# A change to a kernel

A Trainium2 kernel in raw Bass. Each change is traced through the code before it is run; then its result is given, and at the end why.

## The inputs

From the reference program:

~~~python
D_MODEL = 1024
BATCH = 1
SEQ = 256
DEPTH = 1
CHUNK = 64
Q_BLOCK = 128
A_HEADS = 8
A_HEAD_DIM = D_MODEL // 16
A_WIDTH = A_HEADS * A_HEAD_DIM
POOL_WINDOWS = (2, 4, 8, 16)
POOL_GROUPS = len(POOL_WINDOWS)
POOL_WIDTH = D_MODEL // 4
POOL_GROUP_DIM = POOL_WIDTH // POOL_GROUPS
CONV_WIDTH = D_MODEL // 4
CONV_K = 3
N_BRANCH = 3
MIX_WIDTH = A_WIDTH + POOL_WIDTH + CONV_WIDTH
D_FF = 4 * D_MODEL
RMS_EPS = 1e-6
NEG_INF = -1e30
IN_COLS = 3 * A_WIDTH + A_HEADS + POOL_WIDTH + 3 * CONV_WIDTH + N_BRANCH * D_MODEL
MIX_WIDTH_2 = D_MODEL
HEAD_DIM = 64
A_WIDTH_2 = D_MODEL // 4
B_WIDTH = D_MODEL // 2
C_WIDTH = D_MODEL // 4
A_HEADS_2 = A_WIDTH_2 // HEAD_DIM
B_HEADS = B_WIDTH // HEAD_DIM
C_GROUPS = C_WIDTH // HEAD_DIM
IN_COLS_2 = 2 * A_WIDTH_2 + 3 * B_WIDTH + 2 * C_WIDTH
CHUNK_2 = 128
MOBA_BLOCK = 256
MOBA_TOPK = 3
Q_BLK = 64
CONV_WIDTH_2 = 31
MEM_LEN = 256
X_HEADS = 4
X_HEAD_DIM = D_MODEL // X_HEADS
D_FF_2 = 4 * D_MODEL
EPS = 1e-6
def setup_inputs(seed=0):
    out = dict(first_inputs(seed))
    for name, value in second_inputs(seed + 1).items():
        if name != "x":
            out[name + "_2"] = value
    return out
def setup_inputs(seed=0):
    import zlib
    import numpy as np
    out = dict(_drawn_inputs(seed))
    spreads = {}
    factors = {'g_mix_post': 2.904,
     'g_ff_pre': 2.889,
     'g_ff_post': 3.222,
     'b_f': 64.0,
     'pool_scale': 2.904,
     'gate_ln_g_2': 14.076,
     'gate_ln_b_2': 35.165,
     'b_s_2': 25.903,
     'b_dw_2': 3.026,
     'conv_gn_b_2': 20.365,
     'conv_gn_g_2': 4.137,
     'post_ffn_g_2': 2.732}
    for name, (base, spread) in spreads.items():
        noise = np.random.default_rng([zlib.crc32(name.encode()), seed]).standard_normal(out[name].shape)
        drawn = base * np.exp(spread * noise) if base else spread * noise
        out[name] = __import__('jax').numpy.asarray(drawn.astype(out[name].dtype))
    for name, factor in factors.items():
        out[name] = (out[name] * factor).astype(out[name].dtype)
    return out
~~~

## The kernel

This version passes the check below. Parts that the changes do not touch are left out, as marked.

~~~python
from contextlib import ExitStack
import numpy as np
import concourse.bass as bass
import concourse.mybir as mybir
from concourse.alu_op_type import AluOpType as ALU
F32 = mybir.dt.float32
F32R = mybir.dt.float32r
ACT = mybir.ActivationFunctionType
AX = mybir.AxisListType
P = 128
D = 1024
S = 256
NT = S // P
KD = D // P
UK = 2
UN = 512
RING = 4
NEG = -1e30
EPS = 1e-6
NH, DH = 8, 64
XD = 256
WINDOWS = (2, 4, 8, 16)
TAPS3, TAPS31 = 3, 31
FF_STEPS = 8
# ... lines 25 to 30 stand in the diff
           ("conv_gn_g_2", 2), ("conv_gn_b_2", 2), ("gate_ln_g_2", 2), ("gate_ln_b_2", 2))
COL_AT = dict(zip([n for n, _ in COLUMNS], np.cumsum([0] + [k for _, k in COLUMNS]).tolist()))
N_COLS = sum(k for _, k in COLUMNS)
G_MEM, G_MIX, B_ADA, G_FF, G_MIX2, G_X2, G_FF2 = (COL_AT[n] for n in (
    "mem_g_2", "g_mix_pre", "b_ada", "g_ff_pre", "pre_mix_g_2", "pre_x_g_2", "pre_ffn_g_2"))
# ... lines 36 to 51 left out
ADA_FIRST, ADA_LATE, ADA_UNITS, ADA_RING, ADA_UNIT = 16, 40, 48, 6, 20
# ... lines 53 to 87 left out
    for c0 in (2048, 512, 1024):
# ... lines 89 to 97 left out
def ada_source(t, a):
    w = t["w_ada"][0]
    if a < ADA_FIRST:
        rows = w[bass.ds((a % RING) * UK * P, UK * P)]
# ... lines 102 to 114 left out
    def at(self, n):
        return self.sem, self.base + n
# ... lines 117 to 154 left out
        self.taken = shared.stage("hidden_taken", 2 * FF_STEPS - 2)
# ... lines 156 to 164 left out
class Signals:
    def __init__(self, new):
# ... lines 167 to 169 left out
        self.ada_used = new("ada_used")
        self.act_own, self.dve_own, self.pool_own = new("act_own"), new("dve_own"), new("pool_own")
        self.mem_in = new("mem_in")
# ... lines 173 to 179 stand in the diff
        self.ident_ok, self.upper_ok, self.mask_ok, self.dist_ok, self.consts_ok, self.wsT_ok, self.pad_zero = (
            new("ident_ok"), new("upper_f32_ok"), new("mask_ok"), new("dist_ok"), new("consts_ok"), new("wsT_ok"),
# ... lines 182 to 200 left out
        self.q_out, self.k_out = new("q_out"), new("k_out")
# ... lines 202 to 208 stand in the diff
        self.mixers_ps, self.mixers_hi, self.mixers_br = new("mixers_ps"), new("mixers_hi"), new("mixers_br")
        self.gates_out = new("gates_out")
        self.ff_shift_ps, self.ff_shift = new("ff_shift_ps"), new("ff_shift")
        self.merged_two = new("merged_two")
# ... lines 213 to 219 stand in the diff
        self.gate_var, self.gate_rstd, self.v_normed = new("gate_var"), new("gate_rstd"), new("gate_v_normed")
# ... lines 221 to 232 left out
class Memory:
    def __init__(self, nc, ctx):
        def sb(name, shape, dt=F32):
            return ctx.enter_context(nc.sbuf_tensor(name, [P] + shape, dt))
# ... lines 237 to 239 left out
        with nc.sbuf_tensor("ada_ring", [P, 2, UK, UN], F32) as ada_raw, nc.sbuf_tensor("ada_acc", [P, 4, UN], F32) as acc:
# ... lines 241 to 244 left out
        with nc.sbuf_tensor("h_f32", [P, KD, S], F32) as h_f32:
# ... lines 246 to 251 left out
        with nc.sbuf_tensor("mem_k", [P, KD, S], F32) as mem_k:
# ... lines 253 to 257 left out
        self.ada_late = self.qT[:, :, :].rearrange("p a s -> p (a s)")
        self.kT = sb("k_T", [4, S])
        self.v_tok = sb("v_tok", [NT, NH * DH])
        mix = self.mix = sb("mix", [KD, S])
# ... lines 262 to 268 stand in the diff
        self.mask = sb("mask", [S])
        self.dist = sb("neg_dist", [S])
        self.blockmean = sb("block_mean", [P])
        self.cols = sb("vector_columns", [N_COLS])
        self.half = sb("minus_half", [KD])
        self.adacol = sb("ada_cols", [32])
# ... lines 275 to 291 left out
        self.banks = ctx.enter_context(nc.psum_tensor("bank", [P, 8, UN], F32))
        self.bank = [self.banks[:, b, :] for b in range(8)]
# ... lines 294 to 324 left out
    def slot(self, u):
# ... lines 326 to 348 left out
    def then(self, ins):
        self.mark(ins)
        self.wait()
def parts():
    return [(e, tt, c0, c1) for e in range(2) for tt, (c0, c1) in enumerate(CUTS)]
def sp_program(nc, t, out, m, s):
# ... lines 355 to 361 left out
    def load_ada(a):
        slot = ada_slot(a)
# ... lines 364 to 367 left out
        dst = m.ada_raw[slot]
        for i, src in enumerate(ada_source(t, a)):
# ... lines 370 to 399 left out
def act_program(nc, t, m, s):
    act = nc.scalar
    own = Own(act, s.act_own)
    bank, cols, stat, mix, gates = m.bank, m.cols, m.stat, m.mix, m.gates
# ... lines 404 to 412 left out
    def square_sum(turn, tt, src, junk=m.junk):
# ... lines 414 to 419 left out
    def gain_hi(turn, gain, dst, pairs=range(KD // 2), ps=m.chunk_ps, single=None):
# ... lines 421 to 433 left out
        for dst, done in ((m.h_hi, turn.hi), (m.h_f32, turn.made)):
# ... lines 435 to 447 left out
    def load_row(dst, name, sem, c0=0):
        act.dma_start(dst, t[name][0:1, c0:c0 + D].broadcast_to([P, D])).then_inc(sem, DMA)
# ... lines 450 to 461 left out
        for e, tt, c0, c1 in parts():
# ... lines 463 to 469 left out
        for e, tt, c0, c1 in parts():
# ... lines 471 to 479 left out
    act.dma_start(cols[:, :], t["columns"]).then_inc(s.cols_in, DMA)
    act.wait_ge(s.cols_in, DMA)
    act.activation(m.silu_c[:, :], cols[:, 0:KD], ACT.Silu).then_inc(s.silu_ok, 1)
    for tt in range(NT):
        act.wait_ge(s.x_in[tt], DMA)
# ... lines 485 to 516 left out
    after(14)
    act.wait_ge(s.fl_neg, 1)
# ... lines 519 to 526 stand in the diff
            if step == at + 1:
                exponentials(s.att1, g, m.soft1[g])
# ... lines 529 to 539 left out
    for c in range(6):
        for j in range(RING):
# ... lines 542 to 559 left out
            if i == 13:
                act.wait_ge(s.mixers_ps, 1)
                act.wait_ge(s.conv_ok, 1)
                act.activation(m.br_hi[:, 4, :], bank[7][:, 0:S], ACT.Copy, scale=cols[:, C_POOL:C_POOL + 1])
                act.activation(m.br_hi[:, 5, :], bank[7][:, S:2 * S], ACT.Copy,
# ... lines 565 to 574 stand in the diff
            act.copy(two(m.h_hi, 4 * n + 2 * i), m.merged_ps(n, i)).then_inc(s.merged_hi, 1)
    for j in range(2 * RING):
        after(BRANCH + j)
        if j < NT:
            if j == 0:
                act.wait_ge(s.mem_in, DMA)
# ... lines 581 to 598 left out
    act.wait_ge(s.ff_cols, 2)
# ... lines 600 to 612 left out
    def feed_forward(f, post, beside=None):
# ... lines 614 to 647 left out
        for i in range(FF_STEPS - 1):
            last = i == FF_STEPS - 2
# ... lines 650 to 693 left out
    for u0, dst, sem, b0 in ((Q2, m.qT, s.q2_out, 2), (K2, m.kT, s.k2_out, 0)):
# ... lines 695 to 705 left out
        if step in (1, 2, 8, 9):
            g = (1, 2, 8, 9).index(step)
            exponentials(a, g, m.soft2[g])
        if step in (2, 3):
            normalize(a, step - 2, m.soft2[step - 2])
        if step in (4, 5, 13):
# ... lines 712 to 722 left out
        if step in (13, 15):
# ... lines 724 to 828 left out
    def tile_gain(tt, b):
        act.wait_ge(s.tile_turned, 2 * tt + b + 1)
        for k in range(4 * b, 4 * b + 4):
            act.activation(m.h_hi[:, k, tt * P:tt * P + P], m.tile_ps(tt, k), ACT.Copy,
                           scale=cols[:, G_FF2 + k:G_FF2 + k + 1]).then_inc(s.tile_hi, 1)
# ... lines 834 to 840 left out
def dve_program(nc, m, s):
    dve = nc.vector
    own = Own(dve, s.dve_own)
    bank, cols, stat, mix, gates = m.bank, m.cols, m.stat, m.mix, m.gates
# ... lines 845 to 851 left out
    def ada():
# ... lines 853 to 859 left out
        acc = m.ada_acc[:, at:at + n, :].rearrange("p a n -> p (a n)") if a < ADA_LATE else m.ada_late
        slot, loads = ada_slot(a), ada_loads(a)
        w = m.ada_raw[slot][:, k, :] if n == 1 else m.ada_raw[slot].rearrange("p k n -> p (k n)")
        if k == 0:
            dve.wait_ge(s.ada_in[slot], loads * DMA)
        if kc == 0:
# ... lines 866 to 872 stand in the diff
                dve.wait_ge(s.ada_used, a)
            else:
                own.wait()
            ins = dve.scalar_tensor_tensor(out=acc, in0=w, scalar=m.silu_c[:, kc:kc + 1], in1=acc, op0=ALU.mult,
                                           op1=ALU.add)
        if k == 0 and n == 1 and a != ADA_DIRECT[0]:
            own.mark(ins)
        else:
            ins.then_inc(s.ada_used, 1)
# ... lines 882 to 893 left out
    def gain_lo(turn, gain, dst_hi, dst_lo, pairs=range(KD // 2), ps=m.chunk_ps, single=None):
# ... lines 895 to 900 left out
    def shifted(turn, gain, shift, k):
        if k % 2 == 0:
            dve.wait_ge(*turn.hi.at(k + 2))
        dve.tensor_scalar(m.h_f32[:, k, :], m.chunk_ps(k), gain[:, k:k + 1], shift[:, k:k + 1], ALU.mult,
                          ALU.add).then_inc(turn.made.sem, 1)
# ... lines 906 to 912 left out
    def take_half(u_end, b, dst, sem):
        dve.wait_ge(s.used, u_end)
        dve.tensor_copy(dst, bank[b][:, :]).then_inc(sem, 1)
    def take_lo(hi_done, b0, hi, dst, sem, n=0):
        for i in range(2):
            dve.wait_ge(hi_done, n + i + 1)
            dve.tensor_tensor(pair(dst, 2 * i), bank[b0 + i][:, :], as_f32(pair(hi, 2 * i)), ALU.subtract).then_inc(sem, 1)
# ... lines 920 to 942 stand in the diff
        if factor is None:
            ins = dve.tensor_tensor(m.norm[:, tt, cs], bank[b][:, :], row[:, cs], ALU.mult)
        else:
            ins = dve.scalar_tensor_tensor(out=m.norm[:, tt, cs], in0=bank[b][:, :], scalar=factor[:, tt:tt + 1],
                                           in1=row[:, cs], op0=ALU.mult, op1=ALU.mult)
        ins.then_inc(post.scaled.sem, 1)
    def post_add(post, tt, width):
        dve.wait_ge(*post.scaled.at(post.nth(1, tt)))
        dve.wait_ge(*post.rstd.at(tt + 1))
        for n in range(D // width):
            cs = slice(n * width, n * width + width)
            dve.scalar_tensor_tensor(out=m.x[:, tt, cs], in0=m.norm[:, tt, cs], scalar=stat[:, 28 + tt:29 + tt],
                                     in1=m.x[:, tt, cs], op0=ALU.mult, op1=ALU.add).then_inc(post.x.sem, 1)
    def take_scores(a, g, b0, b1, soft, forget):
        dve.wait_ge(*a.scores.at(g + 1))
        mx, negmx, _ = m.pair_stats(g)
        for e, tt, c0, c1 in parts():
            src = bank[b1 if e else b0][:, c0:c1]
# ... lines 961 to 971 left out
        for e, tt, c0, c1 in parts():
# ... lines 973 to 985 left out
    def split_to_branch(src, tile, n, done):
        ks = slice(tile, tile + n)
        own.then(dve.tensor_copy(m.br_hi[:, ks, :], src))
        dve.tensor_tensor(m.br_lo[:, ks, :], src, as_f32(m.br_hi[:, ks, :]), ALU.subtract).then_inc(done, 1)
# ... lines 990 to 1062 left out
        ins = dve.tensor_tensor(m.fl[:, tt, :], bank[4][:, tt * NH:tt * NH + NH], m.bf_row[:, :], ALU.add)
# ... lines 1064 to 1077 left out
    def attention1(step):
        if step == 1:
            rows = slice(0, 2 * NH)
            dve.wait_ge(s.cum_ps, 1)
            dve.wait_ge(s.consts_ok, 1)
# ... lines 1083 to 1085 left out
            dve.scalar_tensor_tensor(out=m.key_sums[rows, :], in0=as_f32(m.key_round[rows, :]),
                                     scalar=m.low_rows[rows, :], in1=bank[7][rows, 0:S], op0=ALU.mult,
                                     op1=ALU.add).then_inc(s.key_sums, 1)
            dve.wait_ge(s.cum_out, 1)
            dve.wait_ge(s.mask_ok, 1)
        for g, at in enumerate(ATT1_AT):
# ... lines 1092 to 1096 left out
        for g, at in enumerate(ATT1_AT):
# ... lines 1098 to 1104 left out
    for c in range(6):
        for j in range(RING):
            i = RING * c + j
# ... lines 1108 to 1117 stand in the diff
                    ins = dve.scalar_tensor_tensor(out=m.br_lo[:, 4 + tile, :], in0=bank[7][:, tile * S:tile * S + S],
                                                   scalar=cols[:, C_POOL + tile:C_POOL + tile + 1],
# ... lines 1120 to 1130 left out
    for n in range(2):
        for br, (units, banks) in enumerate(zip(((0, 1), (2,), (3,)), BRANCH_BANKS[n])):
            for j in units:
                u = BRANCH + RING * n + j
                if j == units[-1]:
# ... lines 1136 to 1141 left out
                    for i in range(2 if br else 0):
# ... lines 1143 to 1145 left out
                        acc = pair(m.h_f32, 4 * n + 2 * i)
                        dve.tensor_tensor(acc, acc, pair(gates, KD * br + 4 * n + 2 * i),
                                          ALU.add).then_inc(s.merged_sum if br == 2 else s.merged_two, 1)
                after(u)
                if n and j == 1:
                    merged_lo(0)
    for j in range(RING):
# ... lines 1153 to 1164 stand in the diff
    after(OUT + RING)
    after(OUT + RING + 1)
    scale_rows(s.ff1t, 0, m.x)
    post_scale(s.post1, 1, 1, OUT_BANKS[1][1], m.rows[:, 0, :])
    post_add(s.post1, 1, D)
# ... lines 1170 to 1172 left out
    dve.wait_ge(s.ff_cols, 2)
# ... lines 1174 to 1183 left out
    dve.wait_ge(s.small_in, SMALL_LOADS * DMA)
    for tile in range(2):
        row = m.bs_row[:, tile, :]
        ins = dve.scalar_tensor_tensor(out=row, in0=bank[3][:, tile * P:tile * P + P],
# ... lines 1188 to 1195 stand in the diff
                for i in range(2):
                    dve.wait_ge(*f.out.at(2 * j + i + 1))
                    h = m.hid[:, 2 * i:2 * i + 2, :]
                    dve.tensor_tensor(h, h, m.banks[:, banks[i]:banks[i] + 2, 0:S],
                                      ALU.add).then_inc(f.taken.sem, 1)
            for i in range(2):
                dve.wait_ge(*(f.taken.at(2 * j + i - 1) if j else f.out.at(i + 1)))
# ... lines 1203 to 1230 left out
        for i in range(FF_STEPS - 1):
            last = i == FF_STEPS - 2
# ... lines 1233 to 1239 left out
            for q in range(RING):
                after(u + RING + q)
                if beside:
                    beside(i, q)
            if not last:
# ... lines 1245 to 1250 stand in the diff
                    for tt in range(NT):
                        post_scale(post, n, tt, 4 + 2 * n + tt, row)
# ... lines 1253 to 1279 left out
    def conv_taps(n):
        for _ in range(n):
            k, tile = taps[0] // 2, taps[0] % 2
            taps[0] += 1
            done = (s.taps0, s.taps1)[tile]
# ... lines 1285 to 1289 left out
            else:
                dve.wait_ge(done, k)
                ins = dve.scalar_tensor_tensor(out=m.conv_y2[:, tile, :], in0=m.pad_u[:, tile, k:k + S], scalar=w,
                                               in1=m.conv_y2[:, tile, :], op0=ALU.mult, op1=ALU.add)
            ins.then_inc(done, 1)
# ... lines 1295 to 1329 left out
        if step in (0, 1, 6, 7):
            g = (0, 1, 6, 7).index(step)
            take_scores(a, g, pair_bank(g), pair_bank(g) + 1, m.soft2[g], False)
        if step in (2, 3, 9, 10):
# ... lines 1334 to 1341 left out
        if step in (13, 15):
# ... lines 1343 to 1423 left out
        if step in (6, 7):
# ... lines 1425 to 1460 left out
def pool_program(nc, t, m, s):
    pool = nc.gpsimd
    own = Own(pool, s.pool_own)
    stat, mix, gates, cols = m.stat, m.mix, m.gates, m.cols
# ... lines 1465 to 1472 left out
        ins = rstd(stat[:, tt:tt + 1], stat[:, 2 + tt:3 + tt], stat[:, 4 + tt:5 + tt], D)
# ... lines 1474 to 1478 left out
    def norm_both(turn):
        pool.wait_ge(*turn.squares.at(NT))
        rstd(stat[:, 0:2], stat[:, 2:4], m.r_token, D).then_inc(turn.rstd.sem, 1)
# ... lines 1482 to 1486 left out
    def post_rstd(post, tt, c=1.0 / D):
        pool.wait_ge(*post.squares.at(post.nth(1, tt)))
        dst = stat[:, 28 + tt:29 + tt]
        own.then(pool.tensor_scalar(stat[:, 26 + tt:27 + tt], stat[:, 21 + 2 * tt:22 + 2 * tt], c,
                                    stat[:, 24 + tt:25 + tt], ALU.mult, ALU.add))
        ins = pool.tensor_tensor(dst, stat[:, 26 + tt:27 + tt], m.half[:, 0:1], ALU.pow)
# ... lines 1493 to 1500 left out
    then_sem(pool.affine_select(out=m.ident[:, :], in_=m.ident[:, :], compare_op=ALU.not_equal, fill=1.0, base=0,
                                pattern=[[-1, P]], channel_multiplier=1), s.ident_ok, 1)
    own.then(pool.memset(m.half[:, :], -0.5))
    then_sem(pool.memset(m.ones[:, :], 1.0), s.ones_ok, 1)
    norm_rows(s.xm)
    def load_small(dst, src):
        pool.dma_start(dst, src).then_inc(s.small_in, DMA)
# ... lines 1508 to 1515 left out
    then_sem(pool.affine_select(out=m.dist[:, :], in_=m.dist[:, :], compare_op=ALU.is_ge, fill=NEG, base=P,
# ... lines 1517 to 1522 stand in the diff
    own.then(pool.memset(m.blockmean[0:64, 0:64], 1.0 / 64))
# ... lines 1524 to 1531 left out
    then_sem(pool.memset(m.pad_u[:, :, :], 0.0), s.consts_ok, 1)
    pool.wait_ge(s.used, 3 * RING - 1)
    fl_at = 3 * NH * DH
    pool.dma_start(m.w_fl[:, :, :], t["w_in"][0][:, fl_at:fl_at + NH].rearrange("(k p) n -> p k n",
                                                                                p=P)).then_inc(s.fl_in, DMA)
    pool.dma_start(m.bf_row[:, :], t["b_f"][0:1, :].broadcast_to([P, NH])).then_inc(s.fl_in, DMA)
# ... lines 1538 to 1540 left out
    for g in range(4):
        c = 64 * (g % 2)
        pool.dma_start(m.wpool[c:c + 64, g // 2, c:c + 64], t["w_pool"][0][g]).then_inc(s.wpool_in, DMA)
    pool.wait_ge(s.small_in, SMALL_LOADS * DMA)
# ... lines 1545 to 1549 left out
    for tile in range(2):
# ... lines 1551 to 1553 left out
        src = m.pad_u[:, tile, 0:padw + S]
        bufs = (m.win_a, m.win_b)
        for step in range(2 * tile + 2):
            shift = 2 ** step
            rows = slice(64, P) if step == 2 * tile + 1 else slice(0, P)
            dst = bufs[step % 2]
# ... lines 1560 to 1563 left out
            src = dst
        for rows, buf in ((slice(0, 64), low), (slice(64, P), src)):
# ... lines 1566 to 1608 left out
def pe_program(nc, m, s):
    pe = nc.tensor
    bank, mix = m.bank, m.mix
    free = {}
    def claim(*banks):
        for b in banks:
            if b in free:
                pe.wait_ge(*free.pop(b))
# ... lines 1617 to 1622 left out
        slot = m.slot(u)
# ... lines 1624 to 1638 left out
    def lead_tokens(u, k0, x_hi, x_lo, outs, first, last, turn, claims):
        pe.wait_ge(s.hi_done, u + 1)
        slot = m.slot(u)
        for k in range(UK):
# ... lines 1643 to 1650 left out
            for tt in reversed(range(NT)):
                tok = slice(tt * P, tt * P + P)
                pe.matmul(outs[tt], x_hi[:, k0 + k, tok], m.lo[:, slot, k, :], start=False, stop=False,
                          skip_group_check=True)
# ... lines 1655 to 1661 left out
    def split_features(u, j, x_hi, x_lo, b0, beside=None):
        pe.wait_ge(s.hi_done, u + 1)
        slot = m.slot(u)
# ... lines 1665 to 1676 left out
    def unit_features(u, k0, x_hi, x_lo, banks, first, last, tiles=4, beside=None):
        pe.wait_ge(s.lo_done, u + 1)
        slot = m.slot(u)
# ... lines 1680 to 1688 left out
    def unit_both(u, k0, x_both, tops, first, last):
        pe.wait_ge(s.lo_done, u + 1)
        slot = m.slot(u)
# ... lines 1692 to 1699 left out
    def unit_tokens(u, k0, x_hi, x_lo, outs, first, last, cols=slice(0, UN), start_first=True, beside=None,
                    tiles=range(NT)):
        pe.wait_ge(s.lo_done, u + 1)
        slot = m.slot(u)
# ... lines 1704 to 1721 left out
    def features(u, j, x_hi, x_lo, b0, beside=None):
        unit_features(u, UK * j, x_hi, x_lo, (b0, b0 + 1), j == 0, j == RING - 1, beside=beside).then_inc(s.used, 1)
    def leading(u, j, x_hi, x_lo, b0, turn):
        lead_features(u, UK * j, x_hi, x_lo, (b0, b0 + 1), j == 0, j == RING - 1, turn).then_inc(s.used, 1)
    def tokens(u, k0, x_hi, x_lo, b0, first, last, beside=None):
        unit_tokens(u, k0, x_hi, x_lo, (bank[b0][:, :], bank[b0 + 1][:, :]), (first,) * NT,
                    (last,) * NT, beside=beside).then_inc(s.used, 1)
# ... lines 1729 to 1731 left out
    def transposes(turn, src, tt, chunks, ps=m.chunk_ps):
# ... lines 1733 to 1745 left out
    def turn_x(turn, post):
        claim(4, 5, 6, 7)
        for tt in range(NT):
# ... lines 1749 to 1768 stand in the diff
        for j in range(RING):
            if n == 0:
                features(u + j, j, m.memT_hi, m.memT_lo, b0, beside=beside if j == RING - 1 else None)
            else:
                tokens(u + j, UK * j, m.memT_hi, m.memT_lo, b0, j == 0, j == RING - 1)
            if j == RING - 1:
                done, c = (s.mem_keys, 1) if n == 0 else (s.mem_values, 2 * n - 4)
# ... lines 1776 to 1783 left out
    pe.wait_ge(s.x_in[0], DMA)
# ... lines 1785 to 1791 left out
    def norm_columns(q, b):
        claim(b)
        pe.wait_ge(s.ada_used, RING * q + RING)
        ada_columns(q, 1, b).then_inc(s.mix_cols_ps, 1)
        free[b] = s.mix_cols, 2 * q + 1
    def next_columns(q):
        def beside(i):
# ... lines 1799 to 1801 left out
    def forget_logits(i):
        if i == 0:
            claim(4)
            pe.wait_ge(s.fl_in, 2 * DMA)
# ... lines 1806 to 1812 left out
    def cumulative():
# ... lines 1814 to 1821 left out
        rows = slice(0, 2 * NH)
# ... lines 1823 to 1825 left out
        free[6], free[7] = (s.cum_out, 1), (s.key_sums, 1)
    def first_sums(b, chunk, w, rhs, first, last):
        for i in range(2):
            c = (2 * i + chunk) * P
            mm = pe.matmul(bank[b][:, i * P:i * P + P], w[:, c:c + P], rhs, start=first and i == 0, stop=last,
                           skip_group_check=True)
# ... lines 1832 to 1840 left out
    for b, chunk, done in ((6, 0, s.first_cols_ps), (0, 1, s.mix_cols_ps)):
        first_sums(b, chunk, m.ada_acc[:, 0, :], m.ones[:, :], False, True).then_inc(done, 1)
    free[0], free[6] = (s.mix_cols, 1), (s.first_cols, 1)
    run_up(1)
    for q in range(RING):
        for j, i in enumerate(FIRST_SLABS):
# ... lines 1847 to 1854 left out
            else:
                beside = None
                if j == RING - 1:
                    beside = next_columns(q + 1) if q < RING - 1 else forget_logits
# ... lines 1859 to 1861 left out
    free[5] = s.v_sum, 4
    free[2] = free[3] = s.k_out, 2
    free[6] = free[7] = s.mixA_out, 2
    def scores(a, g, banks, forget=False):
        for e, tt, c0, c1 in parts():
            rows = slice(64 * e, 64 * e + 64)
# ... lines 1868 to 1873 left out
        free[banks[0]] = free[banks[1]] = a.logits.at(g + 1)
    def add_sums(a, g, banks, i):
        e, tt, c0, c1 = parts()[i]
        head = 2 * g + e
        mm = pe.matmul(bank[banks[e]][:, c0:c1], m.pick[:, head:head + 1].to_broadcast([P, P]),
                       m.key_sums[:, 0:c1 - c0], start=False, stop=True, skip_group_check=True)
# ... lines 1880 to 1888 left out
        free[banks[0]] = free[banks[1]] = a.probT.at(g + 1)
# ... lines 1890 to 1900 left out
        free[b] = a.br.at(g + 1)
    def beside1(step):
        here = ATT1_AT.index(step) if step in ATT1_AT else None
        turn = ATT1_AT.index(step - 5) if step - 5 in ATT1_AT else None
        turned = ATT1_AT.index(step - 6) if step - 6 in ATT1_AT else None
        if here is None and turn is None and turned is None:
            return None
        def beside(i):
            if i == 0 and turned is not None:
                if turned == 0:
                    pe.wait_ge(s.v_sum, 4)
                attend(s.att1, turned, 6, m.turned1[turned])
            if i == 1 and turn is not None:
                turn_prob(s.att1, turn, (6, 7), m.soft1[turn])
            if here is None:
                return
            if i == 0:
                claim(4, 5)
                if here == 0:
                    pe.wait_ge(s.q_out, 2)
                    pe.wait_ge(s.k_out, 2)
                    pe.wait_ge(s.key_sums, 1)
                    pe.wait_ge(s.pick_ok, 1)
                scores(s.att1, here, (4, 5), True)
# ... lines 1925 to 1946 stand in the diff
    claim(0, 1)
    for j in range(RING):
        features(MIX_B + j, j, m.h_hi, m.h_lo, 0, beside=beside1(j))
        attention1(j)
    free[0] = free[1] = s.mixB_out, 2
    for c in range(6):
        b0 = 2 * ((c + 1) % 2)
        claim(b0, b0 + 1)
# ... lines 1955 to 1966 stand in the diff
                pe.wait_ge(s.wpool_in, 4 * DMA)
# ... lines 1968 to 1999 left out
    def turn_last(i):
        if i == 1:
            turn_merged(1, 1)
    claim(*OUT_BANKS[0])
# ... lines 2004 to 2010 stand in the diff
            claim(2 * j + 2, 2 * j + 3)
# ... lines 2012 to 2022 left out
                mm.then_inc(s.post1.ahead.sem, 1)
# ... lines 2024 to 2034 stand in the diff
            for k in range(4 * n, 4 * n + 4):
                ins = pe.transpose(m.tile_ps(tt, k), m.x[:, tt, k * P:k * P + P], m.ident[:, :])
            ins.then_inc(s.tile_turned, 1)
        def product(tt, k, x, w, start=False, stop=False):
            return pe.matmul(bank[tt][:, :], x[:, k, tt * P:tt * P + P], w[:, m.slot(u0 + k // UK), k % UK, :], start=start,
                             stop=stop, skip_group_check=True)
        def rounded(tt, chunks, w):
            pe.wait_ge(s.hi_done if w is m.hi else s.lo_done, u0 + chunks[0] // UK + 1)
# ... lines 2043 to 2061 left out
        free[4] = free[5] = s.tile_lo, KD
        free[6] = free[7] = s.tile_lo, 2 * KD
# ... lines 2064 to 2081 left out
    def feed_forward(f, t, post, beside=None):
        def second_slab(step, tile0):
            pe.wait_ge(*f.made.at(step + 1))
            for q in range(RING):
                if step == 0 and q == 2:
                    pe.wait_ge(*f.taken.at(2))
# ... lines 2088 to 2108 left out
        for i in range(FF_STEPS - 1):
            if i:
                claim(0, 1, 2, 3)
                pe.wait_ge(*f.taken.at(2 * i))
# ... lines 2113 to 2121 left out
        else:
            pe.wait_ge(*f.made.at(FF_STEPS))
# ... lines 2124 to 2128 left out
                    elif q % 2:
                        mm.then_inc(post.ahead.sem, 1)
# ... lines 2131 to 2137 stand in the diff
            pe.wait_ge(*s.mem.lo.at(KD))
        tall_features(MEM_KE + tt, tt, m.memT_hi, m.memT_lo, 2)
# ... lines 2140 to 2148 left out
        free[3] = s.gate_rows, 1
# ... lines 2150 to 2163 left out
    memory_slab(MEM_K0, 0, 2, beside=turn_in2)
# ... lines 2165 to 2167 left out
    free[0], free[1] = (s.glu, 1), (s.glu_sig, 1)
# ... lines 2169 to 2171 left out
    free[2] = free[3] = s.q2_out, 2
# ... lines 2173 to 2175 left out
    free[0] = free[1] = s.k2_out, 2
# ... lines 2177 to 2188 left out
    def gate_mix():
# ... lines 2190 to 2192 left out
        for h in range(4):
            for tt in range(NT):
                c0 = (h // 2) * S + tt * P
# ... lines 2196 to 2198 left out
        free[2] = s.gate_mixed, 1
# ... lines 2200 to 2213 left out
        free[5] = s.conv_var, 1
# ... lines 2215 to 2224 left out
        free[5] = s.conv_scaled, 1
    def follow(step):
        if step in (0, 1, 6, 7):
# ... lines 2228 to 2232 left out
        if step in (4, 5, 11, 13):
            turn2((4, 5, 11, 13).index(step))
        if step in (13, 15):
# ... lines 2236 to 2252 left out
        first, last = j == 0, j == RING - 1
# ... lines 2254 to 2296 left out
        free[b] = s.cross.exp.at(h + 1)
    def cross_turn(h):
        claim(6)
        pe.wait_ge(*s.cross.prob.at(h + 1))
        for kt in range(NT):
            for tt in range(NT):
                c0 = kt * S + tt * P
                ins = pe.transpose(bank[6][:, c0:c0 + P], m.cross_prob[h][:, tt, kt * P:kt * P + P], m.ident[:, :])
        ins.then_inc(s.cross.turned.sem, 1)
        free[6] = s.cross.probT.at(h + 1)
# ... lines 2307 to 2315 left out
        free[7] = s.cross.br.at(h + 1)
# ... lines 2317 to 2331 left out
    for c in range(2):
        b0 = 2 - 2 * c
# ... lines 2334 to 2375 left out
def kernel(**inputs):
# ... lines 2377 to 2380 left out
    for name in _INS:
        a = np.ascontiguousarray(inputs[name])
        arrays[f"in_{name}"] = a
        aps[name] = nc.dram_tensor(f"in_{name}", a.shape, mybir.dt.from_np(a.dtype), kind="ExternalInput").ap()
# ... lines 2385 to 2390 stand in the diff
        aps[name] = nc.dram_tensor(f"in_{name}", a.shape, F32, kind="ExternalInput").ap()
# ... lines 2392 to 2394 left out
~~~

## The check

Each version is built for the chip and then run in the instruction-level simulator with its race detector on. The run must end, and the outputs must be finite and agree with the reference within bounds. A version can fail by a data race, a semaphore race, a deadlock, NaN or inf, wrong values, a read of memory that it has not written, or a refusal by the build. The simulator fills memory that was never written with NaN and refuses most reads of bytes that still belong to an earlier tile.

## Change 1, to the kernel above

~~~diff
--- before.py
+++ after.py
@@ -25,6 +25,10 @@
 FF_LEAD, FF_NEXT, FF_BANKS = (0,), (2, 6), (0, 2)
 CUTS = ((0, P), (P, P + S))
 DMA = 16
+BLOCK = 32
+FOLD_BANK = 3
+GATE_M, FF_SHIFT, FF_SCALE, GATE_F = range(4)
+ROWS = (("b_ada", 2), ("g_mix_post", 0), ("b_ada", 5), ("g_ff_post", 0))
 SMALL_LOADS = 5
 COLUMNS = (("c", 8), ("mem_g_2", 8), ("g_mix_pre", 8), ("b_ada", 48), ("g_ff_pre", 8), ("pre_mix_g_2", 8),
            ("pre_x_g_2", 8), ("pre_ffn_g_2", 8), ("w_dw_2", 62), ("conv_w", 6), ("pool_scale", 2), ("b_dw_2", 2),
@@ -173,7 +177,8 @@
         self.cols_in, self.small_in, self.wpool_in = new("cols_in"), new("small_in"), new("w_pool_in")
         self.fl_in = new("forget_weights_in")
         self.x_in = [new("x_in0"), new("x_in1")]
-        self.mix_rows_in, self.ff_rows_in = new("mix_rows_in"), new("ff_rows_in")
+        self.row_cols_in = new("row_columns_in")
+        self.ada_turned, self.ada_part = new("ada_blocks_turned"), new("ada_part_sums")
         self.post_mix_row_in, self.post_x_row_in, self.post_ff_row_in = (
             new("post_mix_row_in"), new("post_x_row_in"), new("post_ff_row_in"))
         self.out_done = new("out_done")
@@ -202,7 +207,7 @@
         self.fl_ps, self.fl_out, self.fl_neg, self.fl_ln, self.nlogf = (
             new("fl_ps"), new("fl_out"), new("fl_neg"), new("fl_ln"), new("nlogf"))
         self.cum_ps, self.cum_out, self.key_sums = new("cum_ps"), new("cum_out"), new("cum_by_keys")
-        self.gate_row_ps, self.gate_row = new("gate_m_row_ps"), new("gate_m_row")
+        self.gate_row_ps, self.gate_row = new("gate_m_cols_ps"), new("gate_m_row")
         self.mixA_out, self.mixB_out = new("mixA_out"), new("mixB_out")
         self.pooled, self.conv_ok = new("pooled"), new("conv_ok")
         self.conv_in, self.conv_tap = new("conv_in"), new("conv_tap")
@@ -213,7 +218,7 @@
         self.gated, self.merged_sum, self.merged_turned, self.merged_hi, self.merged_lo = (
             new("gated"), new("merged_sum"), new("merged_turned"), new("merged_hi"), new("merged_lo"))
         self.ff_cols_ps, self.ff_cols = new("ff_cols_ps"), new("ff_cols")
-        self.ff_row_ps, self.ff_row = new("gate_f_row_ps"), new("gate_f_row")
+        self.ff_row_ps, self.ff_row = new("gate_f_cols_ps"), new("gate_f_row")
         self.glu, self.glu_sig = new("glu"), new("glu_sig")
         self.q2_out, self.k2_out, self.v2_out = new("q2_out"), new("k2_out"), new("v2_out")
         self.gelu_u, self.gelu_v, self.u_ok = new("gelu_u_in"), new("gelu_v"), new("gelu_u")
@@ -262,7 +267,10 @@
         soft = sb("softmax", [2, 384])
         probT = self.probT = sb("prob_T", [2, 512])
         self.rows = sb("post_rows", [2, D])
-        self.rowtmp = sb("row_tmp", [D])
+        self.ada_turned = sb("ada_blocks_turned", [D])
+        self.ada_part = sb("ada_part_sums", [4, BLOCK])
+        self.row_cols = sb("row_columns", [2, 2, BLOCK])
+        self.fold = sb("block_fold", [P])
         self.pad_u = sb("pad_u", [2, 30 + S])
         self.ident = sb("ident", [P])
         self.ones = sb("ones", [P])
@@ -519,8 +527,7 @@
     own.then(act.activation(m.tmp16[:, 1, :], m.tmp16[:, 0, :], ACT.Exp))
     act.activation(m.tmp16[:, 0, :], m.tmp16[:, 1, :], ACT.Ln, bias=1.0).then_inc(s.fl_ln, 1)
     take_half(16, 6, pair(mix, 0), s.mixA_out)
-    load_row(m.rows[:, 0, :], "b_ada", s.mix_rows_in, 2 * D)
-    load_row(m.rowtmp[:, :], "g_mix_post", s.mix_rows_in)
+    act.dma_start(m.row_cols[:, :, :, :], t["row_columns"]).then_inc(s.row_cols_in, DMA)
     after(15)
     def attention1(step):
         for g, at in enumerate(ATT1_AT):
@@ -565,10 +572,6 @@
                                scale=cols[:, C_POOL + 1:C_POOL + 2]).then_inc(s.mixers_hi, 1)
                 act.copy(m.br_hi[:, 6:8, :], m.conv_y1).then_inc(s.mixers_hi, 1)
                 act.dma_start(m.mem, t["mem_2"][0].rearrange("(a p) d -> p a d", p=P)).then_inc(s.mem_in, DMA)
-        if c == 3:
-            act.wait_ge(s.gate_row, 4)
-            load_row(m.rows[:, 1, :], "b_ada", s.ff_rows_in, 5 * D)
-            load_row(m.rowtmp[:, :], "g_ff_post", s.ff_rows_in)
     def merged_hi(n):
         for i in range(2):
             act.wait_ge(s.merged_turned, 2 * n + i + 1)
@@ -866,7 +869,7 @@
             if a in (ADA_FIRST, ADA_FIRST + KD):
                 dve.wait_ge(s.mix_cols_ps, RING)
             if a == ADA_FIRST + 2 * KD:
-                dve.wait_ge(s.gate_row_ps, 1)
+                dve.wait_ge(s.ada_turned, 1)
             ins = dve.tensor_scalar(acc, w, m.silu_c[:, 0:1], None, ALU.mult)
         else:
             if k == 0:
@@ -920,23 +923,39 @@
     def keys_lo(n, k):
         dve.wait_ge(s.mem_keys_hi, n + 1)
         dve.tensor_tensor(pair(m.mem_k_lo, k), bank[2][:, :], as_f32(pair(m.mem_k_hi, k)), ALU.subtract).then_inc(s.mem_keys, 1)
-    def ada_columns(ps_ok, done, b, n, at, b_at, gain=None):
-        dve.wait_ge(ps_ok, 8)
-        dve.tensor_tensor(m.adacol[:, at:at + n], bank[b][:, 0:n], cols[:, B_ADA + b_at:B_ADA + b_at + n],
-                          ALU.add).then_inc(done, 1)
+    def ada_turn(n):
+        dve.wait_ge(s.ada_used, ADA_FIRST + KD * (n + 1))
+        if n:
+            dve.wait_ge(s.ada_part, n)
+        acc = m.ada_acc[:, 2 * (n % 2):2 * (n % 2) + 2, :].rearrange("p a n -> p (a n)") if n < GATE_F else m.ada_late
+        dve.transpose(m.ada_turned[:, :], acc).then_inc(s.ada_turned, 1)
+    def ada_sum(n):
+        dve.wait_ge(s.ada_turned, n + 1)
+        dve.tensor_reduce(m.ada_part[:, n, :], m.ada_turned[:, :].rearrange("p (j c) -> p j c", c=BLOCK), AX.X,
+                          ALU.add).then_inc(s.ada_part, 1)
+    def folded_columns(ps_ok, done, b, c0, at, b_at, gain=None):
+        dve.wait_ge(ps_ok, 1)
+        for a in range(P // BLOCK):
+            rows = slice(a * BLOCK, a * BLOCK + BLOCK)
+            src = bank[b][rows, c0:c0 + BLOCK].rearrange("p (k a) -> p k a", a=P // BLOCK)[:, :, a]
+            ins = dve.tensor_tensor(m.adacol[rows, at:at + KD], src, cols[rows, B_ADA + b_at:B_ADA + b_at + KD], ALU.add)
+        ins.then_inc(done, 1)
         if gain is not None:
             dve.wait_ge(done, 1)
-            last = m.adacol[:, at + n - KD:at + n]
-            dve.scalar_tensor_tensor(out=last, in0=last, scalar=1.0, in1=cols[:, gain:gain + KD], op0=ALU.add,
+            dst = m.adacol[:, at:at + KD]
+            dve.scalar_tensor_tensor(out=dst, in0=dst, scalar=1.0, in1=cols[:, gain:gain + KD], op0=ALU.add,
                                      op1=ALU.mult).then_inc(done, 1)
-    def ada_row(ps_ok, rows_in, done, dst, b0):
+    def folded_row(ps_ok, done, b, n, i):
         dve.wait_ge(ps_ok, 1)
-        dve.wait_ge(rows_in, 2 * DMA)
-        for i in range(2):
-            cs = slice(i * UN, i * UN + UN)
-            dve.tensor_tensor(dst[:, cs], dst[:, cs], bank[b0 + i][:, :], ALU.add).then_inc(done, 1)
-            dve.wait_ge(done, 2 * i + 1)
-            dve.tensor_tensor(dst[:, cs], dst[:, cs], m.rowtmp[:, cs], ALU.mult).then_inc(done, 1)
+        dve.wait_ge(s.row_cols_in, DMA)
+        part = m.ada_part[:, n, :]
+        dve.tensor_tensor(part, bank[b][:, 0:BLOCK], m.row_cols[:, i, 0, :], ALU.add).then_inc(done, 1)
+        dve.wait_ge(done, 1)
+        dve.tensor_tensor(part, part, m.row_cols[:, i, 1, :], ALU.mult).then_inc(done, 1)
+    def spread_row(done, n, i):
+        dve.wait_ge(done, 2)
+        dve.transpose(m.rows[:, i, :].rearrange("p (j c) -> p j c", c=BLOCK),
+                      m.ada_part[:, n, :].unsqueeze(2).to_broadcast([P, BLOCK, BLOCK])).then_inc(done, 1)
     def post_scale(post, n, tt, b, row, factor=None):
         dve.wait_ge(*post.squares.at(post.nth(n, tt)))
         cs = slice(n * UN, n * UN + UN)
@@ -1108,10 +1127,16 @@
             attention1(RING + i)
             after(GATES + i)
             attended1(RING + i)
-            if c == 4 and j == 2:
-                ada_columns(s.ff_shift_ps, s.ff_shift, 7, 8, 16, 24)
-            if c == 2 and j == 1:
-                ada_row(s.gate_row_ps, s.mix_rows_in, s.gate_row, m.rows[:, 0, :], 0)
+            if i in (9, 15, 19):
+                ada_turn((9, 15, 19).index(i))
+            if i in (10, 16, 19):
+                ada_sum((10, 16, 19).index(i))
+            if i == 21:
+                folded_columns(s.ff_shift_ps, s.ff_shift, FOLD_BANK, BLOCK, 16, 24)
+                folded_columns(s.ff_cols_ps, s.ff_cols, FOLD_BANK, 2 * BLOCK, 24, 32, G_FF)
+                folded_row(s.gate_row_ps, s.gate_row, FOLD_BANK, GATE_M, 0)
+            if i == 22:
+                spread_row(s.gate_row, GATE_M, 0)
             if i == 13:
                 dve.wait_ge(s.mixers_hi, 1)
                 for tile in range(2):
@@ -1153,12 +1178,11 @@
         if j in (2, 3):
             gain_lo(s.mem, cols[:, G_MEM:G_MEM + KD], m.memT_hi, m.memT_lo, range(2 * j - 4, 2 * j - 2))
         if j == RING - 1:
+            dve.wait_ge(s.gate_row, 3)
             for tt in range(NT):
                 post_scale(s.post1, 0, tt, OUT_BANKS[0][tt], m.rows[:, 0, :])
         if j == 1:
             merged_lo(1)
-        if j == 1:
-            ada_columns(s.ff_cols_ps, s.ff_cols, 3, 8, 24, 32, G_FF)
         after(OUT + j)
     post_scale(s.post1, 1, 0, OUT_BANKS[1][0], m.rows[:, 0, :])
     post_add(s.post1, 0, D)
@@ -1188,8 +1212,14 @@
                                        scalar=cols[:, C_LNB + tile:C_LNB + tile + 1], in1=row, op0=ALU.mult, op1=ALU.add)
     ins.then_inc(s.gate_rows, 1)
     def gate_row(step, q):
-        if (step, q) == (5, 1):
-            ada_row(s.ff_row_ps, s.ff_rows_in, s.ff_row, m.rows[:, 1, :], 0)
+        if (step, q) == (4, 3):
+            ada_turn(GATE_F)
+        if (step, q) == (5, 0):
+            ada_sum(GATE_F)
+        if (step, q) == (6, 2):
+            folded_row(s.ff_row_ps, s.ff_row, 0, GATE_F, 1)
+        if (step, q) == (6, 3):
+            spread_row(s.ff_row, GATE_F, 1)
     def feed_forward(f, post, row, width, beside=None):
         def take_hidden(j, banks):
             if j:
@@ -1245,6 +1275,7 @@
                 hidden_lo(i + 1, 0)
             u += 2 * RING
         if post.order is BY_HALF:
+            dve.wait_ge(s.ff_row, 3)
             for q in range(RING):
                 if q % 2:
                     n = q // 2
@@ -1517,6 +1548,12 @@
                                 pattern=[[-1, S]], channel_multiplier=1), s.dist_ok, 1)
     own.then(pool.memset(as_f32(m.pick[:, :]), 0.0))
     own.then(pool.memset(as_f32(m.key_sums[:, :]), 0.0))
+    block = m.fold[:, 0:BLOCK]
+    own.then(pool.tensor_tensor(block, m.ident[:, 0:BLOCK], m.ident[:, BLOCK:2 * BLOCK], ALU.add))
+    for a in (2, 3):
+        own.then(pool.tensor_tensor(block, block, m.ident[:, a * BLOCK:a * BLOCK + BLOCK], ALU.add))
+    for a in (1, 2, 3):
+        own.then(pool.tensor_copy(m.fold[:, a * BLOCK:a * BLOCK + BLOCK], block))
     own.then(pool.memset(m.low_rows[:, :], -1.0))
     own.then(pool.memset(m.low_rows[0:NH, :], 0.0))
     own.then(pool.memset(m.blockmean[:, :], 0.0))
@@ -1749,20 +1786,15 @@
             for n in range(2):
                 pe.wait_ge(*post.x.at(2 * tt + n + 1))
                 transposes(turn, m.x, tt, range(n * KD // 2, (n + 1) * KD // 2))
-    def ada_column(slot, b, i, done):
-        pe.matmul(bank[b][:, i:i + 1], m.ada_acc[:, slot + i // 4, i % 4 * P:i % 4 * P + P], m.ones[:, 0:1], start=True,
-                  stop=True, skip_group_check=True).then_inc(done, 1)
+    def ada_fold(n, out):
+        pe.wait_ge(s.ada_part, n + 1)
+        return pe.matmul(out, m.fold[:, :], m.ada_part[:, n, :],
+                         start=True, stop=True, skip_group_check=True)
     def ada_columns(slot, slabs, b):
         for i in range(slabs):
             for j in range(4):
                 mm = pe.matmul(bank[b][:, 4 * i + j:4 * i + j + 1], m.ada_acc[:, slot + i, j * P:j * P + P],
                                m.ones[:, 0:1], start=True, stop=True, skip_group_check=True)
-        return mm
-    def ada_row(slot, b0):
-        claim(b0, b0 + 1)
-        for i in range(2):
-            row = m.ada_late[:, i * UN:i * UN + UN] if slot is None else m.ada_acc[:, slot + i, :]
-            mm = pe.matmul(bank[b0 + i][:, :], m.ones[:, :], row, start=True, stop=True)
         return mm
     def memory_slab(u, n, b0, after=None, beside=None):
         claim(b0, b0 + 1)
@@ -1925,22 +1957,15 @@
             if i < 4:
                 add_sums(s.att1, here, (4, 5), i)
         return beside
-    def ff_shift(i):
+    def fold_three(i):
         if i == 0:
-            claim(7)
-            pe.wait_ge(s.ada_used, 32)
-        ada_column(2, 7, 2 * i, s.ff_shift_ps)
-        ada_column(2, 7, 2 * i + 1, s.ff_shift_ps)
-        if i == 3:
-            free[7] = s.ff_shift, 1
-    def ff_cols(i):
-        if i == 0:
-            claim(3)
-            pe.wait_ge(s.ada_used, 40)
-        ada_column(0, 3, 2 * i, s.ff_cols_ps)
-        ada_column(0, 3, 2 * i + 1, s.ff_cols_ps)
-        if i == 3:
-            free[3] = s.ff_cols, 1
+            b = FOLD_BANK
+            claim(b)
+            pe.wait_ge(s.consts_ok, 1)
+            ada_fold(GATE_M, bank[b][:, 0:BLOCK]).then_inc(s.gate_row_ps, 1)
+            ada_fold(FF_SHIFT, bank[b][:, BLOCK:2 * BLOCK]).then_inc(s.ff_shift_ps, 1)
+            ada_fold(FF_SCALE, bank[b][:, 2 * BLOCK:3 * BLOCK]).then_inc(s.ff_cols_ps, 1)
+            free[b] = s.gate_row, 1
     def attention1(step):
         if step == 1:
             cumulative()
@@ -1955,12 +1980,8 @@
         for j in range(RING):
             i = RING * c + j
             tokens(GATES + i, UK * j, m.h_hi, m.h_lo, b0, j == 0, j == RING - 1,
-                   beside=ff_shift if (c, j) == (4, 2) else beside1(RING + i))
+                   beside=fold_three if i == 21 else beside1(RING + i))
             attention1(RING + i)
-            if c == 2 and j == 1:
-                pe.wait_ge(s.ada_used, 24)
-                ada_row(0, 0).then_inc(s.gate_row_ps, 1)
-                free[0], free[1] = (s.gate_row, 1), (s.gate_row, 3)
             if i == 13:
                 claim(7)
                 pe.wait_ge(s.pooled, 1)
@@ -2004,7 +2025,7 @@
     for j in range(RING):
         pe.wait_ge(s.merged_lo, j + 1)
         tokens(OUT + j, UK * j, m.h_hi, m.h_lo, OUT_BANKS[0][0], j == 0, j == RING - 1,
-               beside=(ff_cols, turn_last)[j] if j < 2 else None)
+               beside=turn_last if j == 1 else None)
         if j == 0:
             turn_merged(1, 0)
         if j in (1, 2):
@@ -2024,11 +2045,11 @@
     for n, tt in BY_HALF:
         free[OUT_BANKS[n][tt]] = s.post1.scaled.at(s.post1.nth(n, tt))
     def gate_row(step, q):
-        if (step, q) == (5, 1):
+        if (step, q) == (6, 1):
+            claim(0)
             pe.wait_ge(*s.ff1.taken.at(2 * step + 2))
-            pe.wait_ge(s.ada_used, ADA_UNITS)
-            ada_row(None, 0).then_inc(s.ff_row_ps, 1)
-            free[0], free[1] = (s.ff_row, 1), (s.ff_row, 3)
+            ada_fold(GATE_F, bank[0][:, 0:BLOCK]).then_inc(s.ff_row_ps, 1)
+            free[0] = s.ff_row, 1
     def first_slab_by_tile(u0, post):
         def turn(tt, n):
             pe.wait_ge(*post.x.at(2 * tt + n + 1))
@@ -2131,7 +2152,7 @@
         for n, tt in BY_HALF:
             free[4 + 2 * n + tt] = post.scaled.at(post.nth(n, tt))
         for b in range(4):
-            free[b] = f.taken.at(2 * FF_STEPS - 2)
+            free.setdefault(b, f.taken.at(2 * FF_STEPS - 2))
     def early_keys(tt):
         if tt == 0:
             claim(2)
@@ -2385,6 +2406,9 @@
     out = nc.dram_tensor("out", (1, S, D), F32, kind="ExternalOutput").ap()
     packed = {"columns": np.ascontiguousarray(np.concatenate([np.asarray(inputs[n]).reshape(-1, P)
                                                               for n, _ in COLUMNS]).T),
+              "row_columns": np.ascontiguousarray(np.tile(np.stack([np.asarray(inputs[n]).reshape(-1, D)[i].reshape(BLOCK, BLOCK).T
+                                                                    for n, i in ROWS], 1), (P // BLOCK, 1, 1))
+                                                  .reshape(P, 2, 2, BLOCK)),
               "w_s_T": np.ascontiguousarray(np.asarray(inputs["w_s_2"])[0].transpose(2, 0, 1))}
     for name, a in packed.items():
         arrays[f"in_{name}"] = a
~~~

### Trace

1. Hunks in order.
- Constants: `BLOCK`, `FOLD_BANK = 3`, four fold indices and `ROWS`.
- Semaphores: `row_cols_in`, `ada_turned` and `ada_part` replace the two row-load semaphores.
- SBUF: `rowtmp` (4 KiB) becomes `ada_turned` (4 KiB), plus `ada_part`, `row_cols` and `fold`, 512 bytes each per partition.
- ACT: one `row_columns` DMA replaces four `load_row` calls and the `gate_row` wait at c == 3.
- DVE: unit a = 32 waits `ada_turned` 1. New `ada_turn`, `ada_sum`, `folded_columns`, `folded_row` and `spread_row` are placed at i = 9, 10, 15, 16, 19, 21, 22 and at feed-forward steps 4 to 6. Waits for 3 stand before the post scales.
- Pool: builds `fold`.
- PE: `ada_fold`; `fold_three` at i = 21 in bank 3; the last fold at (6, 1) in bank 0; `setdefault` on free banks 0 to 3.
- Host: packs `row_columns`.

2. Is the arithmetic a column sum in the right layout? The Trainium skill's VectorE page gives the DVE transpose as independent 32×32 blocks. Hence `ada_turned[32a+r, 32j+c] = acc[32a+c, 32j+r]`, and the reduction over c gives `ada_part[32a+r, j]`, 32 partial sums for each of four partition blocks. `fold` starts as the sum of four ident slices and is copied three times, so it is 1 where p%32 equals q%32. The matmul leaves bank[q, j] = value[32j + q%32] on all 128 partitions. First entry: q = 0, j = 0 is value 0. Last: q = 127, j = 31 is value 1023.

3. Columns: `adacol[p, k]` must be value[128k+p]. For p = 32a+r that is j = 4k+a, which `"p (k a) -> p k a"` at `[:, :, a]` selects. For a = 3, k = 7, j = 31, rows 96 to 127 receive values 992 to 1023. Each input starts on the output's quadrant, and only one input is PSUM. Offsets 24 and 32 in `B_ADA` match shift and scale as before.

4. Rows: the host reshapes a 1024 vector to [32, 32], transposes to [r, j], stacks to [32, 4, 32] and tiles to [128, 4, 32]. Index i = 0 holds (b_ada 2, g_mix_post), i = 1 holds (b_ada 5, g_ff_post). `folded_row` adds the first and multiplies by the second. `spread_row` broadcasts part[p, j] along c and block-transposes, so rows[p, 32j+c] = part[32a+c, j] = value[32j+c]. The layout closes.

5. Accumulators: n = 0 reads slots 0:2 after `ada_used` 24, n = 1 slots 2:4 after 32, n = 2 slots 0:2 after 40, n = 3 `ada_late` after 48. Unit 32 overwrites slot 0, and its wait on `ada_turned` 1 means the first transpose has finished reading. `ada_turn(n)` waits `ada_part` n, so the single turned buffer was reduced first; `ada_sum(n)` waits n+1. Both are explicit, the second as the VectorE page demands for a same-engine read after write.

6. Can DVE block on its own later units at i = 9, 15, 19? The old code made DVE wait at i = 9 for a PE result needing 24, so that count is issued by then. For 40 at i = 19 the calls to `ada()` are left out. Twenty units precede the gates (`take_half(16, 6...)` ends mix A, then four of MIX_B), so i = 19 is unit 39. `ADA_UNIT = 20` with a lead of RING = 4 would start unit a = 16 after unit 16, giving exactly 40 after unit 39. A start after unit 20 would give 36 and a hang. Printed lines do not decide it; the first reading explains why turn and sum share i = 19.

7. Bank 3 at i = 21: c = 5 has b0 = 0, so tokens write banks 0 and 1 while bank 3 was claimed after c = 4's output. Does DVE read bank 3 while the third fold writes it? `ff_shift_ps` 1 alone is met at the second of three matmuls, and the PSUM page says a same-bank, same-quadrant access by two engines collides. However, `after(GATES + i)` precedes the reads on DVE. Its body is left out; the ring of four slots needs unit 41 used before refilling its slot, and that unit's `used` increment follows the beside work. PE matmuls finish in program order per the TensorE page, so that wait would cover all three folds. This likely closes it, but through an unseen line.

8. Release of bank 3 is `gate_row` 1, which the last of the three bank reads in DVE order increments. DVE is strict FIFO on the TensorE page. `folded_row` overwrites `ada_part` slot 0 only after `gate_row_ps`, hence after the PE read of it. `gate_row` runs 1, 2, 3; `spread_row` waits 2 and `post_scale` waits 3. The removed `gate_row` 4 wait guarded only the removed loads. `ff_cols` still reaches 2.

9. `fold_three` displaces `beside1(25)`. That is harmless only if no attention group has a step 25, 20 or 19 in `ATT1_AT`, which is left out; a restored `beside1(22)` was idle before.

10. Removing the i = 9 row fold leaves banks 0 and 1 with c = 1's release, so c = 3 claims them normally.

11. `fold` is written on Pool with `own.then`, ahead of the `consts_ok` increment that PE awaits before its first fold. `row_cols` is waited by `row_cols_in` 16 before use. No new buffer is read unwritten.

12. Feed-forward: `ada_turn(3)` at (4, 3) and the sum at (5, 0) precede PE's fold at (6, 1), which waits `taken` 14, the stage's full count 2*8-2. Bank 0 is then reused under `ff_row` 1. `setdefault` keeps that entry, and `ff_row` 1 follows `taken` 14, so it is the stronger release; banks 1 to 3 receive the ordinary one. The DVE reads at (6, 2) and (6, 3) come after, and `ff_row` 3 guards the half-wise post scale. Later writes into `qT` follow PE's wait on `ada_part` 4, hence the transpose.

13. Forecast: no printed line yields a certain fault. The riskiest new access is the DVE read of bank 3 beside the third fold, closed by `after(GATES + i)` on the slot-reuse reading; next is the exact count of 40 at i = 19. A pass is the likelier result.

Verdict before the run: it passes the check (chance of passing: 68 in 100).

### Result

The version passed the check.

## Why change 1 passed

A near version failed with a data race:

~~~text
RaceCondition: Single-core race (core 0)
READ(post_rows) without proper synchronization with prior op WRITE(post_rows) which is DVE instruction #405, but this READ is only synchronized with DVE instructions through #403.
Prior Instruction I-2827 : DVE StreamTranspose wait:S[gate_f_row]>=2 out=[dt.float32@post_rows_set+1024:[[2048, 128], [1, 1024]]] in=[dt.float32@ada_part_sums_set+96:[[128, 128], [1, 32], [0, 32]]]  update:S[gate_f_row]++1
[cut]
~~~

From that version to this one:

~~~diff
--- before.py
+++ after.py
@@ -1276,4 +1276,5 @@
             u += 2 * RING
         if post.order is BY_HALF:
+            dve.wait_ge(s.ff_row, 3)
             for q in range(RING):
                 if q % 2:
~~~

The place that the near version shows to break is row 1 of `m.rows`. `spread_row(s.ff_row, GATE_F, 1)` writes it at (6, 3), and `post_scale(post, n, tt, 4 + 2 * n + tt, row)` reads it as an operand soon afterwards, both on the Vector engine. `ff_row` goes to 1 and 2 in the two instructions of `folded_row` and to 3 only when the transpose of `spread_row` completes. `dve.wait_ge(s.ff_row, 3)` therefore orders the read after the write.

The near version lacks only that line. Its message names the write: a StreamTranspose with `wait:S[gate_f_row]>=2`, output at `post_rows_set+1024`, which is row 1, and `update:S[gate_f_row]++1`. The read was synchronized only through #403, while the write is #405. The message as printed, which is cut, does not name the reading instruction; it is likely the first `post_scale` of that branch.

The deciding rule is the checker's, shown by the message: program order on one engine does not cover a read after a write. The Trainium skill's VectorE page agrees, saying the DRAIN does not make such a read safe. For row 0 the same duty falls to `dve.wait_ge(s.gate_row, 3)`. No run without that line is shown.

On a chip. No chip run of this version is shown, and a pass in the simulator leaves that open.

The trace in hindsight. The forecast was right. Step 12 decided it for this place: "`ff_row` 3 guards the half-wise post scale" is the line the near version lacks, and step 8 gave the matching count of `gate_row`. Step 13 ranked bank 3 as riskiest; the near run broke at `post_rows` instead.

Step 2 is false in "32 partial sums for each of four partition blocks": each fold's slice of `ada_part` holds 32 per partition, so 32 × 32 = 1024 per block.

Steps 6, 7 and 9 rested on left-out lines: the count of 40 at i = 19, the body of `after`, and `ATT1_AT`. The pass settles those doubts in the simulator: no hang, no bank 3 conflict and no fault from the displaced `beside1(25)`.

To carry over. When a change makes a row by a late Vector-engine instruction and a later Vector-engine instruction reads it, check that before the reader stands a wait for the count of the last writer or of a later Vector-engine instruction, or an explicit drain, not just a wait for an earlier step of the same semaphore.
